# A change to a kernel

A Trainium2 kernel in raw Bass. Each change is traced through the code before it is run; then its result is given, and at the end why.

## The inputs

From the reference program:

~~~python
D_MODEL = 1024
BATCH = 1
SEQ = 512
DEPTH = 1
CHUNK = 64
EPS = 1e-6
SSM_WIDTH = 512
SSM_GROUP = 16
SSM_GROUPS = SSM_WIDTH // SSM_GROUP
SSM_STATE = 64
DT_MIN = 1e-3
DT_MAX = 1e-1
ATT_HEADS = 8
HEAD_DIM = 128
ATT_WIDTH = ATT_HEADS * HEAD_DIM
Q_BLOCK = 128
N_BRANCHES = 2
IN_SPLITS = (
    SSM_WIDTH,
    SSM_WIDTH + ATT_WIDTH,
    SSM_WIDTH + 2 * ATT_WIDTH,
    SSM_WIDTH + 3 * ATT_WIDTH,
    SSM_WIDTH + 3 * ATT_WIDTH + ATT_HEADS,
    SSM_WIDTH + 3 * ATT_WIDTH + ATT_HEADS + D_MODEL,
)
IN_COLS = SSM_WIDTH + 3 * ATT_WIDTH + ATT_HEADS + N_BRANCHES * D_MODEL
PEER_HEADS = 8
PEER_KEYS = 128
PEER_EXPERTS = PEER_KEYS * PEER_KEYS
PEER_QUERY = 256
PEER_HALF = PEER_QUERY // 2
PEER_TOPK = 16
TOKEN_BLOCK = 128
DEPTH_2 = 2
ROPE_THETA = 10000.0
NORM_EPS = 1e-6
A_HEADS = 8
A_NOPE = 64
A_ROPE = 32
A_KV_RANK = 128
A_V_DIM = 64
A_SCALE = (A_NOPE + A_ROPE) ** -0.5
IDX_HEADS = 8
IDX_DIM = 64
TOPK_MAX = 256
B_HEADS = 4
B_QK_DIM = 64
C_HEADS = 16
def setup_inputs(seed=0):
    out = dict(first_inputs(seed))
    for name, value in second_inputs(seed + 1).items():
        if name != "x":
            out[name + "_2"] = value
    return out
def setup_inputs(seed=0):
    import zlib
    import numpy as np
    out = dict(_drawn_inputs(seed))
    spreads = {}
    factors = {'mix_norm_g': 4.815,
     'ssm_a_re': 64.0,
     'ssm_a_im': 3.64,
     'ssm_log_step': 3.778,
     'ssm_b_re': 4.8,
     'ssm_b_im': 4.864,
     'ssm_c_re': 4.852,
     'ssm_c_im': 4.911,
     'q_norm_g': 8.0,
     'k_norm_g': 8.0,
     'ffn_norm_g': 6.378,
     'norm_mix_2': 4.899,
     'norm_ffn_2': 5.333,
     'norm_final_2': 8.112,
     'ev_kv_gain_2': 8.0,
     'ev_lambda_2': 4.304,
     'ev_subln_2': 22.32,
     'od_cmp_pe_2': 12.622}
    for name, (base, spread) in spreads.items():
        noise = np.random.default_rng([zlib.crc32(name.encode()), seed]).standard_normal(out[name].shape)
        drawn = base * np.exp(spread * noise) if base else spread * noise
        out[name] = __import__('jax').numpy.asarray(drawn.astype(out[name].dtype))
    for name, factor in factors.items():
        out[name] = (out[name] * factor).astype(out[name].dtype)
    return out
~~~

## The kernel

This version passes the check below. Parts that the changes do not touch are left out, as marked.

~~~python
import math
from collections import namedtuple
from contextlib import ExitStack, nullcontext
import numpy as np
import concourse.bass as bass
from concourse import mybir
F32 = mybir.dt.float32
BF16 = mybir.dt.bfloat16
F32R = mybir.dt.float32r
U32 = mybir.dt.uint32
ALU = mybir.AluOpType
ACT = mybir.ActivationFunctionType
AX = mybir.AxisListType
P = 128
T = 512
# ... lines 16 to 21 left out
SSM_W, SSM_H, SSM_G, SSM_S = 512, 16, 32, 64
PAIRS = SSM_G // 2
SSM_T = SSM_W // P
FOX_H = 8
PEER_H, PEER_K, TOPK = 8, 128, 16
SLOTS = PEER_H * TOPK
DSA_H, DSA_SEL = 8, T // 4
# ... lines 29 to 50 left out
    def __init__(self, eng, tally, turn=None, per=0, tick=None):
        self.eng, self.tally, self.turn, self.per, self.tick = eng, tally, turn, per, tick
# ... lines 53 to 91 left out
        self.nc, self.ctx, self.ins = nc, ctx, ins
# ... lines 93 to 103 left out
        self.ps = ctx.enter_context(nc.psum_tensor("ps", [P, 8, T], F32))
# ... lines 105 to 112 left out
    def sbuf(self, ctx, name, shape, dt=F32, at_line=False):
        self.names += 1
        gap = -self.used % LINE if at_line else 0
        if gap:
            ctx.enter_context(self.nc.sbuf_tensor(f"gap_{self.names}", [P, gap // 4], F32))
        size = math.prod(shape[1:]) * (2 if dt == BF16 else 4)
        self.used += gap + -(-size // 32) * 32
        return ctx.enter_context(self.nc.sbuf_tensor(f"{name}_{self.names}", shape, dt))
# ... lines 121 to 129 left out
        self.core, self.used = core, core.used
# ... lines 131 to 139 left out
        self.core.used = self.used
    def sbuf(self, name, shape, dt=F32, at_line=False):
        return self.core.sbuf(self.memory, name, shape, dt, at_line)
# ... lines 143 to 145 left out
class Norm:
    def __init__(self, c, ctx, gain, dest, rstd=None, squares=None):
        self.c, self.gain, self.dest = c, gain, dest
# ... lines 149 to 160 left out
    def sum(self, pe):
        for k in range(KD):
            pe.wait_ge(self.squared, k + 1)
            mm = self.c.nc.tensor.matmul(self.c.ps[:, 7, :], self.c.ones[:, :], self.squared_x[:, k, :], start=(k == 0), stop=(k == KD - 1))
        mm.then_inc(self.summed, 1)
        spin(self.c, 6, 30)
        pe.wait_ge(self.rooted, 1)
# ... lines 168 to 194 left out
    def __init__(self, c, ctx, gain, tiles, plain=None):
# ... lines 196 to 238 left out
class Late:
    def __init__(self, c, ctx, wide=True, rows=False):
# ... lines 241 to 243 left out
    def sum(self, pe):
        c = self.c
        if self.rows:
            for t in range(TT):
                mm = c.nc.tensor.matmul(c.ps[:, 6, t:t + 1], c.sum_squares[:, t * P:(t + 1) * P], c.ones[:, 0:1], start=True, stop=True)
            mm.then_inc(self.summed, 1)
        if self.wide:
            c.nc.tensor.matmul(c.ps[:, 7, :], c.ones[:, :], c.sum_squares[:, :], start=True, stop=True).then_inc(self.summed, 1)
# ... lines 252 to 269 left out
class Weights:
    def __init__(self, turns, per_turn, source, kt=KD, parts=1, can_split=2):
        self.turns, self.per_turn, self.source, self.parts = turns, per_turn, source, parts
# ... lines 273 to 280 left out
    def halves(self, c, b):
        of, at = (c.w_halves, b) if b < 2 else (c.more_halves, b - 2)
# ... lines 283 to 299 left out
class SplitAhead:
    def __init__(self, c, ahead, n, pieces=1):
# ... lines 302 to 305 left out
        self.made = 0
# ... lines 307 to 319 left out
    def high(self, act):
        high, _, whole = self.piece(self.made)
        act.wait_ge(*self.w.first_in(self.c, self.made // self.pieces))
        high_half(self.c.nc, high, whole).then_inc(self.c.early_high.sem, 1)
        self.made += 1
    def low(self, eng, of):
        for n in range(self.n):
            eng.wait_ge(self.c.early_high.sem, self.base + n + 1)
            high, low, whole = self.piece(n)
            low_half(of, low, whole, high).then_inc(self.c.early_low.sem, 1)
# ... lines 330 to 371 left out
def projection(c, ctx, w, evacuate, rhs=None, ahead=None, whole=None, before={}, after={}, norm=None, between={}, unrolled=(), alternate=False,
# ... lines 373 to 376 left out
    turns, per_turn, parts = w.turns, w.per_turn, w.parts
    mm_done, bank_free, high, low = (ctx.sem(n) for n in ("mm_done", "bank_free", "high", "low"))
# ... lines 379 to 390 left out
    def turn_loop(eng, body, first=0, last=turns):
# ... lines 392 to 430 left out
    def gpsimd(pool):
        if "pool" in before:
            before["pool"](pool)
        def body(i, first=0):
            for b in range(first, per_turn):
                pool.wait_ge(high, i * per_turn + (b + 1))
                high_of, low_of, raw = w.flat(c, b)
                low_half(nc.gpsimd, low_of, raw, high_of).then_inc(low, 1)
# ... lines 439 to 447 left out
    def tensor(pe):
# ... lines 449 to 455 left out
        def body(i):
            for b in range(per_turn):
                part, bank = b % parts, first_bank + b // parts + (per_turn // parts * (i % 2) if alternate else 0)
# ... lines 459 to 491 left out
    def scalar(act):
        if behind is not None:
            act.sem_inc(mm_done, per_turn)
        def split(i, b):
# ... lines 496 to 499 left out
            high_of, _, raw = w.flat(c, b)
            high_half(nc, high_of, raw).then_inc(high, 1)
# ... lines 502 to 582 left out
def columns(w, turns, per_turn, col0=0):
# ... lines 584 to 590 left out
def project_copy(c, w, dest, ahead=None, before={}, after={}, norm=None, between={}, **more):
    nc = c.nc
    def act(eng, i, wait_tile, bank_free, split):
        for b in range(w.per_turn):
            wait_tile(b)
            nc.scalar.activation(tile_of(dest, i, w.per_turn, b), c.ps[:, b, :], ACT.Copy).then_inc(bank_free, 1)
            split(b)
    project(c, w, {"act": act}, ahead=ahead, before=before, after=after, norm=norm, between=between, **more)
def project_scaled(c, w, dest, ahead=None, before={}):
    nc = c.nc
    assert w.turns == 1
    with c.stage() as ctx:
        copied, scaled = ctx.sem("copied"), ctx.sem("scaled")
        def act(eng, i, wait_tile, bank_free, split):
            for b in range(w.per_turn):
                wait_tile(b)
                nc.scalar.activation(dest[:, b, :], c.ps[:, b, :], ACT.Copy).then_inc(copied, 1)
# ... lines 608 to 610 left out
        def scale(pool):
            for b in range(w.per_turn):
                pool.wait_ge(copied, b + 1)
                nc.gpsimd.tensor_tensor(dest[:, b, :], dest[:, b, :], c.rstd[:, :], ALU.mult).then_inc(scaled, 1)
            pool.wait_ge(scaled, w.per_turn)
        project(c, w, {"act": act}, ahead=ahead, before=before, after={"pool": scale}, ctx=ctx, tail=(6, 30))
def project_add(c, w, dest, rhs, whole=None, ahead=None, before={}, next_gain=None, plain=None, first=None, ctx=None, ready=None, first_bank=0):
# ... lines 618 to 621 left out
    with c.stage() if ctx is None else nullcontext(ctx) as ctx:
        feed = None if next_gain is None else Feed(c, ctx, next_gain, tiles, plain)
        def dve(eng, i, wait_tile, bank_free):
            for b in range(tiles):
                wait_tile(b)
                d = tile_of(dest, i, tiles, b)
# ... lines 628 to 630 left out
        def act(eng, i, wait_tile, bank_free, split):
            for b in range(tiles):
                for part in range(w.parts):
                    split(b * w.parts + part)
# ... lines 635 to 644 left out
        how.update(rhs=rhs, ahead=ahead, whole=whole, unrolled=unrolled if alternate or first is None else "all", alternate=alternate)
# ... lines 646 to 649 left out
def project_swiglu(c, ctx, w, dest, ahead):
# ... lines 651 to 653 left out
    scaled, gated, rescaled, made, dest_high, dest_low = (ctx.sem(n) for n in ("scaled", "gated", "rescaled", "made", "dest_high", "dest_low"))
    def act(eng, i, wait_tile, bank_free, split):
        for j in range(2):
            eng.wait_ge(scaled, i * 2 + (j + 1))
            nc.scalar.activation(gate[:, j, :], gate[:, j, :], ACT.Silu).then_inc(gated, 1)
            split(2 * j)
            eng.wait_ge(made, i * 2 + (j + 1))
            high_half(nc, tile_of(dest.high, i, 2, j), gate[:, j, :]).then_inc(dest_high, 1)
            split(2 * j + 1)
    def dve(eng, i, wait_tile, bank_free):
        v = nc.vector
        for j in range(2):
            wait_tile(2 * j)
            eng.wait_ge(dest_low, i * 2 + (j + 1))
            v.tensor_tensor(gate[:, j, :], c.rstd[:, :], c.ps[:, 2 * j, :], ALU.mult).then_inc(scaled, 1)
            eng.wait_ge(gated, i * 2 + (j + 1))
            eng.sem_inc(bank_free, 1)
            v.tensor_tensor(gate[:, j, :], gate[:, j, :], c.rstd[:, :], ALU.mult).then_inc(rescaled, 1)
            wait_tile(2 * j + 1)
            eng.wait_ge(rescaled, i * 2 + (j + 1))
            v.tensor_tensor(gate[:, j, :], gate[:, j, :], c.ps[:, 2 * j + 1, :], ALU.mult).then_inc(made, 1)
            eng.wait_ge(made, i * 2 + (j + 1))
            eng.sem_inc(bank_free, 1)
            eng.wait_ge(dest_high, i * 2 + (j + 1))
            low_half(v, tile_of(dest.low, i, 2, j), gate[:, j, :], tile_of(dest.high, i, 2, j)).then_inc(dest_low, 1)
    def invert(dve):
        dve.sem_inc(dest_low, 2)
        late.invert(dve)
        late.wait(dve)
    def ready(pe, b, x):
# ... lines 684 to 721 stand in the diff
        if first is None:
            project(c, w, {"act": act, "pe": pe, "dve": dve}, ctx=ctx, **how)
        else:
            project_both(c, first, projection(c, ctx, w, {"act": act, "pe": pe, "dve": dve}, behind=first, own_halves=True, **how))
ROWS_N = 256
class RowWeights:
    per_turn = 2
    def __init__(self, w, outputs, buffers=None, first=ROWS_N):
        self.split, self.split_at, self.can_split = 0, 0, 1
        self.view = w.rearrange("(k p) n -> p k n", p=P)
        pieces = []
        for col, n, name, func in outputs:
# ... lines 734 to 742 left out
        for col, n, dest, func in pieces:
# ... lines 744 to 747 left out
            self.chunks[-1].append((at, col, n, dest, func))
# ... lines 749 to 753 left out
    def columns(self, j):
        return sum(n for _, _, n, _, _ in self.chunks[j])
# ... lines 756 to 776 left out
    def loaded(self, j):
        return self.base[j % 2] + 16 * sum(len(self.chunks[x]) for x in range(j % 2, j + 1, 2))
    def count(self, c):
# ... lines 780 to 782 left out
        for b in range(2):
            c.rows_in[b].n += 16 * sum(len(x) for x in self.chunks[b::2])
        return True
def project_rows(c, w, beside={}, ahead=None, late=None, added=None):
# ... lines 787 to 792 left out
    ctx = c.stage()
    high, low, mm_done, copied, part_copied = (ctx.sem(n) for n in ("rows_high", "rows_low", "rows_done", "rows_copied", "rows_part_copied"))
    w.copied = copied
# ... lines 796 to 800 left out
    with nc.Block() as block:
# ... lines 802 to 850 left out
        def _(act):
# ... lines 852 to 872 left out
            for j in range(n_chunks):
                for t in range(TT):
                    act.wait_ge(mm_done, TT * j + t + 1)
                    for x, (at, _, n, (name, to), func) in enumerate(w.chunks[j][:w.used[j]]):
                        dest, found = w.buffers[name][:, t, to:to + n], c.ps[:, t, at:at + n]
# ... lines 878 to 899 left out
def ffn_weights(w_gate, w_up, w_down):
# ... lines 901 to 904 left out
    def part(i, b):
# ... lines 906 to 908 left out
def ffn(c, weights, next_gain, ahead=None, plain=None):
# ... lines 910 to 912 left out
        first, ready = project_swiglu(c, ctx, w_gate_up, a, w_down)
        project_add(c, w_down, c.xT, a, ahead=ahead, next_gain=next_gain, plain=plain, first=first, ctx=ctx, ready=ready, first_bank=4)
def store_normed(c, gained, out):
    nc = c.nc
    with c.stage() as ctx:
        rows = ctx.sbuf("rows", [P, TT, D])
        late = Late(c, ctx, wide=False, rows=True)
        transposed, copied, stored = ctx.sem("transposed"), [ctx.sem(f"copied{h}") for h in range(2)], ctx.sem("stored")
        out_rows = out[0].rearrange("(t p) d -> p t d", p=P)
        bank = lambda t, h: (2 * t + h) % 6
        with nc.Block() as block:
# ... lines 924 to 934 left out
            def _(act):
                late.root(act)
                late.wait(act)
                for t in range(TT):
                    act.wait_ge(transposed, 2 * t + 1)
                    nc.scalar.activation(rows[:, t, 0:T], c.ps[:, bank(t, 0), :], ACT.Identity, scale=c.rstd_rows[:, t:t + 1]).then_inc(copied[0], 1)
# ... lines 941 to 954 left out
def attention(c, turns, units, scale, staging, sinks, lag=3, whole=None):
# ... lines 956 to 965 left out
    with c.stage() as ctx:
# ... lines 967 to 973 left out
        scaled = ctx.sem("scaled")
# ... lines 975 to 985 left out
        def moved(eng, i, u, t):
            tiles, sem = (act_tiles, pt_act) if t in act_tiles else (dve_tiles, pt_dve)
            eng.wait_ge(sem, i * (n_units * movers) + (u * movers + tiles.index(t) + 1))
        with nc.Block() as block:
            @block.sync
            def _(sp):
                sp.sem_inc(pv_done, n_units)
                def body(i):
                    for s in sorted(slots, key=lambda s: last_user[s]):
                        hold(sp, pv_done, i * n_units + (last_user[s] + 1), c.sp_tick)
                        for dest, source in staging[s](i):
                            sp.dma_start(dest, source).then_inc(staged[s], 16)
# ... lines 998 to 1076 left out
            def _(act):
                def read_out(i, u):
                    act.wait_ge(pv_done, i * n_units + (n_units + u + 1))
                    nc.scalar.activation(sinks[u](i), units[u]["sum"], ACT.Copy).then_inc(o_read, 1)
# ... lines 1081 to 1109 left out
            def _(dve):
                def body(i):
# ... lines 1112 to 1124 left out
                    for s in range(n_steps + lag):
                        if s < n_steps:
# ... lines 1127 to 1132 left out
                            else:
                                top_op.then_inc(scaled, 1)
                                dve.wait_ge(scaled, i * n_steps + (s + 1))
# ... lines 1136 to 1141 left out
def paired_attention(c, pairs, beside=None, spare=None):
# ... lines 1143 to 1160 left out
    with c.stage() as ctx:
# ... lines 1162 to 1166 left out
        turned, moved_act, moved_dve, weighed, o_read = (ctx.sem(x) for x in ("turned", "moved_act", "moved_dve", "weighed", "o_read"))
        def wait_moved(eng, last, engine=None):
# ... lines 1169 to 1181 left out
        with nc.Block() as block:
# ... lines 1183 to 1263 left out
            def _(pool):
                for s, (p, t) in enumerate(steps):
                    for a in range(2):
                        if not on_dve(t, a):
                            pool.wait_ge(summed if mixed else inverted, s + 1)
                            of = probs[s % p_bufs][:, a, 0:width[t]]
                            nc.gpsimd.tensor_scalar(of, of, inverse[:, s % p_bufs, a:a + 1], None, ALU.mult).then_inc(normed_pool, 1)
            @block.vector
            def _(dve):
                v = nc.vector
                def normalise(s):
# ... lines 1275 to 1286 left out
                    if on_dve(t, 1):
                        dve.wait_ge(inverted, s + 1)
                        of = probs[n][:, 1, 0:width[t]]
# ... lines 1290 to 1425 left out
        self.zed, self.exped, self.logged, self.ready, self.summed, self.copied, self.cum_low, self.moved = (
            ctx.sem(n) for n in ("zed", "exped", "logged", "ready", "summed", "copied", "cum_low", "moved"))
# ... lines 1428 to 1438 left out
        self.c.nc.scalar.activation(e, e, ACT.Exp, scale=-1.0).then_inc(self.exped, 1)
# ... lines 1440 to 1464 left out
SPANS = T // PH
# ... lines 1466 to 1476 left out
        self.S = [ctx.sbuf(n, [P, PAIRS, SPANS]) for n in ("s_re", "s_im")]
# ... lines 1478 to 1485 left out
def ssm(c, A, w_u, w_qk, ahead, qkT, ygT, y_dram):
    with c.stage() as ctx:
        tables = SsmTables(ctx, ygT)
        entry(c, A, tables, w_u, w_qk, qkT)
        scan(c, tables, w_qk, ahead, qkT, ygT, y_dram)
class EntryNorm:
    def __init__(self, c, ctx, gain, rows, scaled, squares):
        self.c, self.gain, self.rows, self.scaled = c, gain, rows, scaled
# ... lines 1494 to 1497 left out
        self.gain_in, self.squared, self.rooted, self.inverted, self.scaled_act, self.scaled_dve, self.turned, self.high, self.low = (
            ctx.sem(n) for n in ("gain_in", "squared", "rooted", "inverted", "scaled_act", "scaled_dve", "turned", "x_high", "x_low"))
# ... lines 1500 to 1517 left out
    def sum(self, pe):
        self.turn_given(pe)
        pe.wait_ge(self.masks_set, 2)
        spin(self.c, 7, 16)
        pe.wait_ge(self.scaled_act, 2)
        pe.wait_ge(self.scaled_dve, 2)
        for k in range(KD):
            if k >= 4:
                pe.wait_ge(self.low, k - 3)
            for t in range(TT):
                tr = self.c.nc.tensor.transpose(self.c.ps[:, 4 + k % 4, t * P:(t + 1) * P], self.scaled[:, t, k * P:(k + 1) * P], self.c.ident[:, :])
            tr.then_inc(self.turned, 1)
# ... lines 1530 to 1548 left out
def entry(c, A, tb, w_u, w_qk, room):
    nc = c.nc
    with c.stage() as ctx:
# ... lines 1552 to 1557 left out
        rows, scaled = (room[:, at:at + KD, :].rearrange("p (t two) n -> p t (two n)", two=2) for at in (0, KD))
        norm = EntryNorm(c, ctx, A["mix_norm_g"][0], rows, scaled, tb.product[:, 0:KD, :].rearrange("p q n -> p (q n)"))
        consts_in, param_in, rows_in, c_in, ones_set, masks_set, mag_set, angle, trig, half_set, reached, turned, moved, u_out = (
# ... lines 1561 to 1608 left out
        def parameters(dve):
# ... lines 1610 to 1651 left out
            for n in (1, 2, 4):
                last = [pw(x, n, n + 1).to_broadcast([P, n, PAIRS]) for x in range(2)]
# ... lines 1654 to 1662 left out
        def reach(dve):
# ... lines 1664 to 1675 left out
            made = [tb.reach[:, x, :, :].rearrange("p q (r h) -> p q r h", h=SSM_H) for x in range(2)]
            part = tb.product[:, :, :].rearrange("p q (r h) -> p q r h", h=SSM_H)
# ... lines 1678 to 1709 left out
        def move(act, groups):
            for n in groups:
# ... lines 1712 to 1715 left out
                else:
                    x = n - KD
                    view = bank.rearrange("p (t q two h) -> p two t q h", t=SSM_T, two=2, h=SSM_H)
                    for two in range(2):
                        half = slice(two * SSM_S, (two + 1) * SSM_S)
                        nc.scalar.activation(tb.c[x][half, :, :].rearrange("p (t q) h -> p t q h", t=SSM_T), view[half, two], ACT.Copy,
                                             scale=-1.0 if x else 1.0).then_inc(moved, 1)
# ... lines 1723 to 1744 left out
def scan(c, tb, w_qk, ahead, qkT, ygT, y_dram):
    nc = c.nc
    with c.stage() as ctx:
        carry = [ctx.sbuf(f"carry{x}", [P, PAIRS, P]) for x in range(2)]
        small = [tb.product[:, 4 * x:4 * x + 4, :].rearrange("p q n -> p (q n)").rearrange("p (q n) -> p q n", q=PAIRS) for x in range(4)]
        filled, moved, kernel_done, kernel_out, carried, swept, cleared, diagonal, banded, y_done, y_out, y_saved = (
# ... lines 1751 to 1816 left out
        def sweeps(dve):
# ... lines 1818 to 1822 left out
            made = [carry[x].rearrange("p q (r h) -> p q r h", h=SSM_H) for x in range(2)]
            part = tb.product[:, :, :].rearrange("p q (r h) -> p q r h", h=SSM_H)
# ... lines 1825 to 1835 left out
            def all_step(level, down):
                d = 1 << level
                to, of = (slice(3 * d - 1, SPANS, 2 * d), slice(2 * d - 1, SPANS - d, 2 * d)) if down else (slice(2 * d - 1, SPANS, 2 * d), slice(d - 1, SPANS, 2 * d))
# ... lines 1839 to 1873 left out
        project_copy(c, w_qk, qkT, ahead, ctx=ctx, ahead_by_dve=True, tail=(6, 12), before={"sp": load_u, "dve": sweeps}, after={"sp": lambda sp: sp.wait_ge(y_saved, 16 * 4)},
                     between={1: {"pe": fill, "act": move}, 4: {"act": band}, 6: {"pe": outputs, "act": gelus}})
def merge(c, A, ygT, yg_in, attT, weights, ahead):
    nc = c.nc
    w_merge, w_out = weights
    with c.stage() as ctx:
        mixed = ctx.sbuf("mixed", [P, T])
        sig = ctx.sbuf("sig", [P, 3, T])
        part = ctx.sbuf("part", [P, 2, T])
# ... lines 1883 to 1926 left out
        first = projection(c, ctx, w_merge, {"act": act, "dve": dve, "pe": yg_ready}, [c.h, c.h, yg, yg], w_out, before={"pe": start, "act": yg_high_half, "dve": yg_low_half},
                           after={"dve": lambda eng: eng.wait_ge(mixed_low, KD)})
        project_add(c, w_out, c.xT, mixed_halves, ahead=ahead, first=first, ctx=ctx, ready=ready, first_bank=4)
# ... lines 1930 to 1973 left out
    per_turn = 4
# ... lines 1975 to 2002 left out
class Opening:
    gathers, values = 2, 2
# ... lines 2005 to 2018 left out
class AddRows:
# ... lines 2020 to 2023 left out
        self.turned, self.added, self.squared, self.summed, self.high, self.low = (ctx.sem(n) for n in ("turned", "added", "squared", "summed", "x_high", "x_low"))
        self.rooted, self.inverted, self.spread, self.copied = (ctx.sem(n) for n in ("rstd_rooted", "rstd_inverted", "rstd_spread", "rstd_copied"))
# ... lines 2026 to 2034 left out
    def wait_tile(self, pe, k):
        pe.wait_ge(self.low, k + 1)
# ... lines 2037 to 2049 left out
    def dve(self, dve):
# ... lines 2051 to 2061 left out
        total, of = c.sum_squares[:, :], self.squares
# ... lines 2063 to 2094 left out
HC = 2 * PEER_H
def peer_scores(c, w_query, gain, sub_keys, route, room, ahead):
    nc = c.nc
    per_turn = w_query.per_turn
    with c.stage() as ctx:
# ... lines 2100 to 2103 left out
        keys_in, turned, moved, copied, scored, scores_out, searched = (
# ... lines 2105 to 2107 left out
        quarters = HC // 4
# ... lines 2109 to 2169 left out
CAND_AT = [sum(CAND_ROWS[:i]) for i in range(TOPK)]
CANDS = sum(CAND_ROWS)
CAND_RUNS = [(0, 1), (1, 2), (2, 3), (3, 4), (4, 5), (5, 8), (8, 16)]
class Route:
# ... lines 2174 to 2188 left out
        self.both = ctx.sbuf("both", [P, 3, SLOTS], U32)
        self.at_f = ctx.sbuf("at_f", [P, 2, SLOTS])
        self.key_no = ctx.sbuf("key_no", [P, 2, SLOTS])
        self.tables = ctx.sbuf("tables", [P, 3, TOPK])
        self.keys = ctx.sbuf("keys", [P, PEER_K])
        self.total = ctx.sbuf("total", [P, PEER_H])
        self.tables_in, self.less, self.exped, self.routed = (ctx.sem(n) for n in ("tables_in", "less", "exped", "routed"))
# ... lines 2196 to 2211 left out
    def pairs(self, step, t):
        v = self.c.nc.vector
        pair = self.of_tile(self.top, t)
        for first, last in CAND_RUNS:
            n = CAND_ROWS[first]
            wide = [P, PEER_H, last - first, n]
            to = self.sums[:, :, CAND_AT[first]:CAND_AT[first] + (last - first) * n].rearrange("p h (i j) -> p h i j", j=n)
# ... lines 2219 to 2264 left out
def peer_gates(c, w_early, route, halves, h_row, opening):
# ... lines 2266 to 2281 left out
    with c.stage() as ctx:
# ... lines 2283 to 2292 left out
        keys_set, turned, moved, first_pool, first_dve, second_made, summed, copied = (
# ... lines 2294 to 2299 left out
        with nc.Block() as block:
# ... lines 2301 to 2334 left out
            def _(pool):
# ... lines 2336 to 2350 left out
                pool.wait_ge(route.tables_in, 32)
                for m in range(w_early.split, EARLY_LEAD + 1):
                    u_rest(m)
                pool.wait_ge(moved, 1)
                put(0, 0)
                u_rest(EARLY_LEAD + 1)
                for n in range(DENSE):
                    for group in range(groups):
                        if group + 1 < groups:
                            put(n, group + 1)
                        elif n + 1 < DENSE:
                            pool.wait_ge(moved, n + 2)
# ... lines 2363 to 2371 left out
            def _(pe):
# ... lines 2373 to 2381 left out
                def turn(n):
                    pe.wait_ge(route.routed, n + 1)
                    if n >= 1:
                        pe.wait_ge(moved, n)
                    for x, table in enumerate((route.key_no[:, 0, :], route.key_no[:, 1, :], route.gates[:, :])):
                        tr = nc.tensor.transpose(c.ps[:, 7, x * P:(x + 1) * P], table, c.ident[:, :])
                    tr.then_inc(turned, 1)
# ... lines 2389 to 2424 left out
            def _(act):
# ... lines 2426 to 2436 left out
                def move(n):
                    act.wait_ge(turned, n + 1)
                    if n >= 2:
                        act.wait_ge(summed, (n - 1) * quads)
                    nc.scalar.activation(slots[:, n % 2, :, :], c.ps[:, 7, 0:3 * P].rearrange("p (x k) -> p x k", x=3), ACT.Copy).then_inc(moved, 1)
                def copy(n, q):
# ... lines 2443 to 2447 left out
                    nc.scalar.activation(spread[block_no % 2][:, :, at:at + QUAD].rearrange("p i t -> p t i"),
                                         c.ps[:, q % 4, :].rearrange("p (t i) -> p t i", t=QUAD), ACT.Copy).then_inc(copied, 1)
                act.sem_inc(u_high, w_early.split)
                act.wait_ge(route.tables_in, 32)
                nc.scalar.activation(keys_ps, keys[:, :], ACT.Copy).then_inc(keys_set, 1)
                for m in range(EARLY_LEAD):
                    if m == 2:
                        for x in range(2):
                            act.wait_ge(row_turned, x + 1)
                            nc.scalar.activation(h_row[:, x * T:(x + 1) * T], c.ps[:, x, :], ACT.Copy).then_inc(row_copied, 1)
# ... lines 2458 to 2477 left out
            def _(dve):
                v = nc.vector
                step = Chain(dve, c.dve_step)
                dve.wait_ge(route.tables_in, 32)
# ... lines 2482 to 2497 left out
                for n in range(DENSE):
                    route.pairs(step, n + 1)
                    dve.wait_ge(turned, n + 1)
                    dve.wait_ge(moved, n + 1)
# ... lines 2502 to 2508 left out
def peer_experts(c, uT, uv, route, h_row, ring, room, opening, next_gain, ahead):
# ... lines 2510 to 2520 left out
        ahead = [x for x in (b + 2, b + 3) if late(x)]
# ... lines 2522 to 2527 left out
    with c.stage() as ctx:
# ... lines 2529 to 2543 left out
        idx_set, dotted, acted, scaled, used, zeroed, finished, act_read, dve_read, last_sum = (
            ctx.sem(n) for n in ("idx_set", "dotted", "acted", "scaled", "used", "zeroed", "finished", "act_read", "dve_read", "last_sum"))
# ... lines 2546 to 2553 left out
        with nc.Block() as block:
# ... lines 2555 to 2645 left out
            def _(act):
# ... lines 2647 to 2672 left out
                nc.scalar.activation(result[:, 0, :], c.ps[:, 0:2, :].rearrange("p b n -> p (b n)"), ACT.Copy).then_inc(act_read, 1)
# ... lines 2674 to 2676 left out
                nc.scalar.activation(result[:, 2, 0:T], c.ps[:, 4, :], ACT.Copy).then_inc(act_read, 1)
                act.wait_ge(act_read, 2)
            @block.vector
            def _(dve):
# ... lines 2681 to 2686 left out
                def step(r, b, more):
# ... lines 2688 to 2700 left out
                    v.tensor_tensor_reduce(out=ring[s][:, 0:D], in0=ring[s][:, 0:D], in1=h_row[:, :], scale=1.0, scalar=0.0,
# ... lines 2702 to 2707 left out
                    v.tensor_tensor(weights[:, s:s + 1], acts[:, s:s + 1], route.gates[:, bass.ds(r * PER + b, 1)], ALU.mult).then_inc(scaled, 1)
# ... lines 2709 to 2711 left out
                    dve.wait_ge(scaled, r * PER + (b + 1))
# ... lines 2713 to 2724 left out
def tile_norm(c, ctx, buf, first, tiles, gain, factor, work):
# ... lines 2726 to 2733 left out
    def act_part(act):
        for b in range(tiles):
            act.wait_ge(summed, b + 1)
            nc.scalar.activation(work[:, b, :], c.ps[:, 4 + b, :], ACT.Sqrt, bias=c.eps[:, 0:1], scale=1.0 / P).then_inc(rooted, 1)
# ... lines 2738 to 2743 left out
        step = Chain(dve, c.dve_step)
        dve.wait_ge(gain_in, 16)
        step(nc.vector.tensor_scalar(gains[:, :], gains[:, :], factor, None, ALU.mult))
        for b in range(tiles):
            dve.wait_ge(rooted, b + 1)
            nc.vector.reciprocal(work[:, b, :], work[:, b, :]).then_inc(inverted, 1)
        for b in range(tiles):
            dve.wait_ge(inverted, b + 1)
            tile = buf[:, first + b, :]
            nc.vector.scalar_tensor_tensor(tile, tile, gains[:, 0:1], work[:, b, :], ALU.mult, ALU.mult).then_inc(normed, 1)
        dve.wait_ge(normed, tiles)
    return {"sp": sp_part, "act_first": act_first, "act": act_part, "pe": pe_part, "dve": dve_part}
# ... lines 2756 to 2772 stand in the diff
    view = w.rearrange("(k p) n -> p k n", p=P)
    return [((slice(None), slice(None), slice(r * n, (r + 1) * n)), view[:, :, col:col + n]) for r in range(P // n)]
LAM_INIT = 0.8 - 0.6
A_SCALE = (64 + 32) ** -0.5
EV = dict(nope=0, rope=512, ckv=768, krope=896, iq=928, ik=1440, iw=1504, qb=1512, kb=2024, vb=2536)
def even_weights(A):
    w_in = A["ev_w_in"][0]
    view = w_in.rearrange("(k p) n -> p k n", p=P)
    def in_pieces(col, n):
        wide = P // n
        return [((slice(None), slice(None), slice(x * wide, (x + 1) * wide)), view[:, :, col + x * wide:col + (x + 1) * wide]) for x in range(n)]
    def shared(i, b):
# ... lines 2785 to 2787 left out
    rows = RowWeights(w_in, [(EV["vb"], T, 2, ACT.Copy), (EV["ckv"], P, 0, ACT.Copy), (EV["iw"], DSA_H, 1, ACT.Copy)])
    return dict(rows=rows, qk=columns(w_in, 2, 4, EV["qb"]), shared=Weights(2, 4, shared), nope=columns(w_in, 1, 4, EV["nope"]),
                out=columns(A["ev_w_out"][0], 2, 4))
def even_mix(c, A, w, ahead, oT):
    nc = c.nc
    w_in = A["ev_w_in"][0]
    with c.stage() as ctx:
        vb = ctx.sbuf("vb", [P, TT, T])
        rope = RopeTables(c, ctx, (64, 32))
        tables = rope.of
# ... lines 2798 to 2801 left out
        values = ctx.sbuf("values", [P, TT, DSA_H * 64])
        with c.stage() as choosing:
# ... lines 2804 to 2811 left out
            up = KeysAndValues(c, choosing, A["ev_w_uk"][0], A["ev_w_uv"][0], keysT, knT, values)
            with c.stage() as scoring:
                w["rows"].buffers = [ckv, iw, vb]
                with c.stage() as norming:
                    added = AddRows(c, norming, by_rows(oT), [score[:, t, :] for t in range(TT)] + [knT[:, t, :] for t in range(TT)])
                    project_rows(c, w["rows"], {"sp": lambda sp: (rope.load(sp), lam.load(sp), up.load(sp)), "pe": added.widen, "dve": lambda dve: rope.scale(dve, added)}, w["shared"],
                                 added, added)
                iqT = oT[:, 0:DSA_H // 2, :]
                latents_before, latents_after = latents(c, scoring, A["ev_kv_gain"][0], ckv, keysT)
                dests = [ikT[:, :], krope[:, :], qrT[:, 0, :], qrT[:, 1, :]] + [iqT[:, b, :] for b in range(4)]
                angles = [tables[64], tables[32], tables[32], tables[32]] + [tables[64]] * 4
                scales = [1.0, 1.0, A_SCALE, A_SCALE] + [1.0] * 4
                given = latents_before["dve"]
# ... lines 2825 to 2831 stand in the diff
                work = norming.sbuf("work", [P, DIFF_H, T])
                subln = tile_norm(c, norming, oT, 4, DIFF_H, A["ev_subln"][0], 1.0 - LAM_INIT, work)
                given = subln["dve"]
                subln["dve"] = lambda dve: (search(dve, 0, 2), given(dve), search(dve, 2, None))
                project_scaled(c, w["nope"], qnT, w["out"], before=subln)
        def pair(j):
            half = lambda b: slice(64 * b, 64 * b + 64)
            rows = lambda b: slice(32 * (2 * (j % 2) + b), 32 * (2 * (j % 2) + b) + 32)
            return dict(scores=lambda b: [(qnT[half(b), j, :], knT[half(b), j, :]), (qrT[rows(b), j // 2, :], krope[rows(b), :])],
                        mask=lambda t: add_mask[:, t, 0:P * (t + 1)], v=lambda b, x: values[:, x, (2 * j + b) * 64:(2 * j + b) * 64 + 64], gate=None,
                        out=lambda b: c.ps[half(b), 7, :], first=True, last=True, sink=oT[:, j, :])
        paired_attention(c, [pair(j) for j in range(DSA_H // 2)])
        o_halves = c.halves(ctx, "o", [P, KD, T])
# ... lines 2845 to 2848 left out
        self.lam, self.both, self.dots = (ctx.sbuf(n, shape) for n, shape in (("lam", [P, 4, 64]), ("both", [P, 2, 64]), ("dots", [P, 2])))
# ... lines 2850 to 2866 left out
class KeysAndValues:
    def __init__(self, c, ctx, w_uk, w_uv, keysT, knT, values):
        self.c, self.given, self.keysT, self.knT, self.values = c, (w_uk, w_uv), keysT, knT, values
        self.w_uk, self.w_ukT = (values[:, t, :].rearrange("p (j n) -> p j n", n=P) for t in range(2))
        self.w_uv = values[:, TT - 1, :].rearrange("p (h d) -> p h d", d=64)
        self.up_in, self.turned, self.moved, self.made, self.copied = (ctx.sem(n) for n in ("up_in", "up_turned", "up_moved", "made", "copied"))
# ... lines 2873 to 2876 left out
    def pe(self, pe, part):
        c, mm = self.c, self.c.nc.tensor.matmul
        if part == 0:
# ... lines 2880 to 2882 left out
            tr.then_inc(self.turned, 1)
        elif part == 1:
            pe.wait_ge(self.moved, 1)
            for j in range(4):
                for two in range(2):
                    r = slice(64 * two, 64 * two + 64)
                    made = mm(c.ps[r, self.banks[j], :], self.w_ukT[:, j, r], self.keysT[:, :], start=True, stop=True)
                made.then_inc(self.made, 1)
        else:
            for t in range(TT):
                pe.wait_ge(self.copied, t + 1)
                mm(c.ps[:, self.banks[t], :], self.keysT[:, t * P:(t + 1) * P], self.w_uv[:, :, :].rearrange("p h d -> p (h d)"), start=True, stop=True).then_inc(self.made, 1)
    def act(self, act, part):
        c, copy = self.c, self.c.nc.scalar.activation
        if part == 0:
            act.wait_ge(self.turned, 1)
            copy(self.w_ukT[:, :, :], c.ps[:, 4, :].rearrange("p (j c) -> p j c", j=4), ACT.Copy).then_inc(self.moved, 1)
        elif part == 1:
            for j in range(4):
                act.wait_ge(self.made, j + 1)
                copy(self.knT[:, j, :], c.ps[:, self.banks[j], :], ACT.Copy, scale=A_SCALE).then_inc(self.copied, 1)
        else:
            for t in range(TT):
                act.wait_ge(self.made, 4 + t + 1)
                copy(self.values[:, t, :], c.ps[:, self.banks[t], :], ACT.Copy).then_inc(self.copied, 1)
            act.wait_ge(self.copied, 4 + TT)
def differential(c, w, rope64, vb, oT, lam, score, best, left, add_mask, index):
# ... lines 2910 to 2912 left out
    with c.stage() as ctx:
# ... lines 2914 to 2925 left out
        def beside(dve, s):
# ... lines 2927 to 2940 left out
def latents(c, ctx, gain, ckv, keysT):
# ... lines 2942 to 2945 left out
    gain_in, squared, averaged, inverted, rooted, normed, banks_read, turned, copied = (
        ctx.sem(n) for n in ("gain_in", "squared", "averaged", "inverted", "rooted", "normed", "banks_read", "turned", "copied"))
# ... lines 2948 to 2964 left out
    def turn(pe):
# ... lines 2966 to 2969 left out
        tr.then_inc(turned, 1)
    def copy(act):
        act.sem_inc(banks_read, 1)
        act.wait_ge(turned, 1)
        nc.scalar.activation(keysT[:, :], c.ps[:, 0, :], ACT.Copy).then_inc(copied, 1)
        act.wait_ge(copied, 1)
    return {"sp": sp_part, "act_first": act_first, "act": act_part, "dve": dve_part}, {"pe": turn, "act": copy}
def index_scores(c, ctx, iqT, ikT, iw, score, best, left, up, relus):
# ... lines 2978 to 2982 left out
    made, rectified, summed = ctx.sem("made"), ctx.sem("rectified"), ctx.sem("summed")
    steps = [(t, h) for t in range(1, TT) for h in range(IH)]
    def tensor(pe):
        for n, (t, h) in enumerate(steps):
# ... lines 2987 to 2989 left out
            nc.tensor.matmul(c.ps[:, n % 4, 0:width[t]], iqT[r, h // 2, t * P:(t + 1) * P], ikT[r, 0:width[t]],
                             start=True, stop=True).then_inc(made, 1)
# ... lines 2992 to 2994 left out
    def scalar(act):
        for n, (t, h) in enumerate(steps):
            if n >= 1 and steps[n - 1][1] == IH // 2 + 1:
                up.act(act, t - 1)
            act.wait_ge(made, n + 1)
            if n >= 4:
                act.wait_ge(summed, n - 3)
            nc.scalar.activation(relus[:, n % 4, 0:width[t]], c.ps[:, n % 4, 0:width[t]], ACT.Relu, scale=64 ** -0.5).then_inc(rectified, 1)
    def vector(dve):
# ... lines 3004 to 3006 left out
        for n, (t, h) in enumerate(steps):
# ... lines 3008 to 3014 left out
            if h == IH - 1:
                dve.wait_ge(summed, n + 1)
                last = score[:, t, t * P:(t + 1) * P]
# ... lines 3018 to 3023 left out
def take_best(c, step, score, best, left, tiles, n):
    v = c.nc.vector
    of = [(t, best[:, t, :], left[t], left[t] if n else score[:, t, 0:P * (t + 1)]) for t in tiles]
    for t, eight, after, before in of:
        step.mark(v.max(eight, before))
    step.wait()
    for t, eight, after, before in of:
# ... lines 3031 to 3060 left out
def odd_mix(c, A, w, ahead):
    nc = c.nc
    w_in = A["od_w_in"][0]
    with c.stage() as ctx:
        oT = ctx.sbuf("oT", [P, KD, T])
        with c.stage() as mixing:
# ... lines 3067 to 3073 left out
            def projections(load, vcT, after):
                with c.stage() as inner:
# ... lines 3076 to 3080 left out
                    dests = [qT[:, n, :] for n in range(KD)] + [kT[:, n, :] for n in range(6)] + [vcT[:, n, :] for n in range(2)]
# ... lines 3082 to 3095 left out
def compressed(c, A, w, qT, kT, order, pcT, vcr, key_tokens, projections):
# ... lines 3097 to 3100 left out
    with c.stage() as ctx:
# ... lines 3102 to 3137 left out
        padded, made, biased, hid, spread_done, k_made, k_done, v_made, v_done, pe_turned, pe_moved = (
            ctx.sem(n) for n in ("padded", "made", "biased", "hid", "spread_done", "k_made", "k_done", "v_made", "v_done", "pe_turned", "pe_moved"))
        scored, topped, less, exped, shared, weighed, turned, copied = (
            ctx.sem(n) for n in ("scored", "topped", "less", "exped", "shared", "weighed", "turned", "copied"))
        made_bank, score_bank, turn_bank = (4, 6), (2, 3, 5, 7), (4, 6, 0, 2)
        full = [P, NSA_H, NP]
        with nc.Block() as block:
# ... lines 3145 to 3165 left out
            def _(pe):
# ... lines 3167 to 3170 left out
                for z in range(2):
# ... lines 3172 to 3177 left out
                    mm.then_inc(made, 1)
# ... lines 3179 to 3193 left out
                for t in range(TT):
# ... lines 3195 to 3197 left out
                    tr.then_inc(turned, 1)
                    spin(c, score_bank[1], 4)
            @block.scalar
            def _(act):
                copy_tokens(act, value_tokens, vcT, 1, 1)
                for z in range(2):
# ... lines 3204 to 3208 left out
                    nc.scalar.activation(tokens[z][:, 4, 0:2 * PAIRS_L:2], c.ps[:, 1, z * PAIRS_L:(z + 1) * PAIRS_L], ACT.Copy).then_inc(pe_moved, 1)
# ... lines 3210 to 3212 left out
                for z in range(2):
                    act.wait_ge(made, z + 1)
                    nc.scalar.activation(pe_bias[:, z:z + 1], c.ps[:, made_bank[z], 4 * CMP_N:4 * CMP_N + 1], ACT.Copy).then_inc(biased, 1)
# ... lines 3216 to 3220 left out
                for b in range(2):
                    nc.scalar.activation(kc_pairs[half(b), :, b, :], c.ps[half(b), 0, 0:2 * NP].rearrange("p (i n) -> p i n", i=2), ACT.Copy).then_inc(k_done, 1)
# ... lines 3223 to 3226 left out
                nc.scalar.activation(vcr[:, :, :], c.ps[:, 1, 0:P].rearrange("p (i d) -> p i d", i=2), ACT.Copy).then_inc(v_done, 1)
                for t in range(TT):
                    act.wait_ge(turned, t + 1)
                    nc.scalar.activation(pcT[:, :, t * P:(t + 1) * P], c.ps[:, turn_bank[t], :].rearrange("p (m q) -> p m q", m=4), ACT.Copy).then_inc(copied, 1)
# ... lines 3231 to 3261 left out
def nsa_attention(c, qT, kT, vs, vw, order, pcT, vcr, oT):
    TILES = NSA_HPG
    def pair(i, j, kind):
        half = lambda b: slice(64 * b, 64 * b + 64)
        tile = TILES * i + j
        made = dict(scores=lambda b: [(qT[half(b), tile, :], kT[half(b), i + 2 + 2 * kind, :])], mask=None,
                    v=lambda b, x: (vs, vw)[kind][:, x, i * P + 64 * b:i * P + 64 * b + 64],
                    gate=lambda t: order[:, t, 1 + kind, 2 * tile:2 * tile + 2],
                    out=lambda b: c.ps[half(b), 7, :], first=kind == 0, last=kind == 1, sink=oT[:, tile, :] if kind else None)
        if kind == 0:
            rows = lambda b: slice(32 * (2 * (j % 2) + b), 32 * (2 * (j % 2) + b) + 32)
            made["add"] = lambda b: (vcr[rows(b), i, :], pcT[rows(b), 2 * i + j // 2, :])
        return made
# ... lines 3275 to 3278 left out
          "od_w_in od_cmp_pe od_cmp_w1 od_cmp_w2 od_w_out ffn_w_gate ffn_w_up ffn_w_down").split()
def constants():
    row, token = np.arange(P), np.arange(T)
    made = {
        "c_ident": np.eye(P),
        "c_causal": np.where(row[None] <= row[:, None], 0.0, NEG),
        "c_minus_tri": np.where(row[:, None] <= token[None], -1.0, 0.0),
        "c_cands": np.tile(np.stack([CAND_AT, PEER_K * np.diff(CAND_AT, prepend=0), np.arange(TOPK)]), (P, 1, 1)),
        "c_keys": np.tile(np.arange(PEER_K), (P, 1)),
    }
    for dim in (32, 64):
        rates = (10000.0 ** (-np.arange(0, dim, 2) / dim)).astype(np.float32)
# ... lines 3291 to 3296 stand in the diff
            swap[r - dim // 2 if second else r + dim // 2, r] = 1.0 if second else -1.0
        made[f"c_swap{dim}"] = swap
    block = np.arange(CMP_N + 1)
    query = np.arange(TT)[None, :, None] * P + row[:, None, None]
    seen = (block * CMP_STRIDE + CMP_LEN - 1 <= query) & (block < CMP_N)
    made["c_cmp_add"], made["c_cmp_seen"] = np.where(seen, 0.0, NEG), seen
    return {name: table.astype(np.float32) for name, table in made.items()}
def build(nc, ins, out):
    with ExitStack() as ctx:
        c = Core(nc, ctx, ins)
        w_query = columns(ins["peer_w_query"][0], PEER_H // 2, 4)
        w_even, w_odd = even_weights(ins), odd_weights(ins)
# ... lines 3309 to 3318 left out
def kernel(**inputs):
# ... lines 3320 to 3324 left out
    arrays["peer_uv"] = np.concatenate([np.asarray(inputs["peer_u"])[0], np.asarray(inputs["peer_v"])[0]], axis=1)
    arrays["peer_uT"] = np.asarray(inputs["peer_u"])[0].reshape(CHUNKS, P, KD, P).transpose(0, 3, 2, 1).reshape(CHUNKS, P, D)
    arrays.update(constants())
    arrays = {name: np.ascontiguousarray(a) for name, a in arrays.items()}
# ... lines 3329 to 3334 left out
~~~

## The check

Each version is built for the chip and then run in the instruction-level simulator with its race detector on. The run must end, and the outputs must be finite and agree with the reference within bounds. A version can fail by a data race, a semaphore race, a deadlock, NaN or inf, wrong values, a read of memory that it has not written, or a refusal by the build. The simulator fills memory that was never written with NaN and refuses most reads of bytes that still belong to an earlier tile.

## Change 1, to the kernel above

~~~diff
--- before.py
+++ after.py
@@ -684,38 +684,50 @@
         pe.wait_ge(dest_low, 2 + x + 1)
     return projection(c, ctx, w, {"act": act, "dve": dve}, ahead=ahead, before={"act": late.root, "dve": invert}, between={1: {}}, behind_tile={(0, 0): late.sum},
                       after={"dve": lambda eng: eng.wait_ge(dest_low, 2 * w.turns + 2)}), ready
-def project_rope(c, w, tables, scales, dest, ahead=None, before={}, after={}, beside=None, unturned=None, first=None):
+def project_rope(c, w, tables, scales, dest, ahead=None, before={}, after={}, beside=None, unturned=None, first=None, dims=None):
     nc = c.nc
     per_turn = w.per_turn
     with c.stage() as ctx:
-        raw = ctx.sbuf("raw", [P, per_turn, T])
-        part = ctx.sbuf("part", [P, 2, T])
+        moved = ctx.sbuf("moved", [P, per_turn, T])
         copied, swapped, scaled = ctx.sem("copied"), ctx.sem("swapped"), ctx.sem("scaled")
         table = tables if callable(tables) else lambda i, b: tables[b]
         turned = lambda i, b: unturned is None or i * per_turn + b < unturned
+        by_pe = lambda i, b: dims is not None and dims[i * per_turn + b] != 64
+        swaps_before = lambda i, b: sum(by_pe(0, x) for x in range(i * per_turn + b)) if dims is not None else 0
+        quarters = [(slice(32 * q, 32 * q + 32), slice(32 * (q ^ 1), 32 * (q ^ 1) + 32)) for q in range(4)]
         def act(eng, i, wait_tile, bank_free, split):
             for b in range(per_turn):
                 wait_tile(b)
                 if turned(i, b):
-                    nc.scalar.activation(raw[:, b, :], c.ps[:, b, :], ACT.Copy).then_inc(copied, 1)
+                    if by_pe(i, b):
+                        nc.scalar.activation(moved[:, b, :], c.ps[:, b, :], ACT.Copy).then_inc(copied, 1)
+                    else:
+                        for to, of in quarters:
+                            last = nc.scalar.activation(moved[to, b, :], c.ps[of, b, :], ACT.Copy)
+                        last.then_inc(copied, 1)
                 split(b)
         def pe(eng, i, b, bank_free):
-            if not turned(i, b):
+            if not turned(i, b) or not by_pe(i, b):
                 return
             eng.wait_ge(copied, i * per_turn + (b + 1))
-            nc.tensor.matmul(c.ps[:, 4 + b, :], table(i, b)[0][:, :], raw[:, b, :], start=True, stop=True).then_inc(swapped, 1)
+            nc.tensor.matmul(c.ps[:, 4 + b, :], table(i, b)[2][:, :], moved[:, b, :], start=True, stop=True).then_inc(swapped, 1)
         def dve(eng, i, wait_tile, bank_free):
             for b in range(per_turn):
+                wait_tile(b)
                 if not turned(i, b):
-                    wait_tile(b)
                     nc.vector.tensor_tensor(dest(i, b), c.ps[:, b, :], c.rstd[:, :], ALU.mult).then_inc(bank_free, 1)
                     continue
                 scale = scales(i, b) if callable(scales) else scales[b]
-                eng.wait_ge(swapped, i * per_turn + (b + 1))
-                nc.vector.scalar_tensor_tensor(dest(i, b), c.ps[:, b, :], scale, table(i, b)[1][:, :], ALU.mult, ALU.mult).then_inc(scaled, 1)
-                nc.vector.scalar_tensor_tensor(part[:, b % 2, :], c.ps[:, 4 + b, :], scale, table(i, b)[2][:, :], ALU.mult, ALU.mult).then_inc(scaled, 1)
+                nc.vector.scalar_tensor_tensor(dest(i, b), c.ps[:, b, :], scale, table(i, b)[0][:, :], ALU.mult, ALU.mult).then_inc(scaled, 1)
+                if by_pe(i, b):
+                    eng.wait_ge(swapped, swaps_before(i, b) + 1)
+                    other = c.ps[:, 4 + b, :]
+                else:
+                    eng.wait_ge(copied, i * per_turn + (b + 1))
+                    other = moved[:, b, :]
+                nc.vector.scalar_tensor_tensor(moved[:, b, :], other, scale, table(i, b)[1][:, :], ALU.mult, ALU.mult).then_inc(scaled, 1)
                 eng.wait_ge(scaled, i * (2 * per_turn) + (2 * b + 2))
-                nc.vector.tensor_tensor(dest(i, b), dest(i, b), part[:, b % 2, :], ALU.add).then_inc(bank_free, 1)
+                nc.vector.tensor_tensor(dest(i, b), dest(i, b), moved[:, b, :], ALU.add).then_inc(bank_free, 1)
                 if beside is not None:
                     beside(eng, i * per_turn + b)
         how = dict(ahead=ahead, before=before, after=after, unrolled=("all" if unturned is not None else () if beside is None else ("dve",)))
@@ -2756,17 +2768,17 @@
 class RopeTables:
     def __init__(self, c, ctx, dims):
         self.c, self.dims = c, dims
-        self.of = {dim: (ctx.sbuf("swap", [P, P]), ctx.sbuf("cos", [P, T]), ctx.sbuf("sin", [P, T])) for dim in dims}
+        self.of = {dim: (ctx.sbuf("cos", [P, T]), ctx.sbuf("sin", [P, T]), *([ctx.sbuf("swap", [P, P])] if dim != 64 else [])) for dim in dims}
         self.tables_in, self.scaled = ctx.sem("tables_in"), ctx.sem("tables_scaled")
     def load(self, sp):
         for dim in self.dims:
-            for table, name in zip(self.of[dim], ("swap", "cos", "sin")):
+            for table, name in zip(self.of[dim], ("cos", "sin", "swap")):
                 sp.dma_start(table[:, :], self.c.ins[f"c_{name}{dim}"]).then_inc(self.tables_in, 16)
     def scale(self, dve, late):
-        dve.wait_ge(self.tables_in, 48 * len(self.dims))
+        dve.wait_ge(self.tables_in, 16 * sum(len(tables) for tables in self.of.values()))
         late.wait_wide(dve)
         for dim in self.dims:
-            for table in self.of[dim][1:]:
+            for table in self.of[dim][0:2]:
                 self.c.nc.vector.tensor_tensor(table[:, :], table[:, :], self.c.rstd[:, :], ALU.mult).then_inc(self.scaled, 1)
         dve.wait_ge(self.scaled, 2 * len(self.dims))
 def repeated(w, col, n):
@@ -2825,7 +2837,7 @@
                 latents_before["dve"] = lambda dve: (lam.dve(dve), given(dve))
                 latents_before["act_zero"] = lam.act
                 project_rope(c, w["shared"], lambda i, b: angles[4 * i + b], lambda i, b: scales[4 * i + b], lambda i, b: dests[4 * i + b], w["qk"],
-                             latents_before, latents_after, unturned=len(dests))
+                             latents_before, latents_after, unturned=len(dests), dims=[64 if of is tables[64] else 32 for of in angles])
             search = differential(c, w, tables[64], vb, oT, lam, score, best, left, add_mask, lambda ctx: index_scores(c, ctx, iqT, ikT, iw, score, best, left, up, oT[:, 4:8, :]))
             qnT = oT[:, 0:DSA_H // 2, :]
             with c.stage() as norming:
@@ -3291,6 +3303,9 @@
         angles = (token.astype(np.float32)[:, None] * rates[None]).T
         made[f"c_cos{dim}"] = np.tile(np.cos(angles), (P // dim * 2, 1))
         made[f"c_sin{dim}"] = np.tile(np.sin(angles), (P // dim * 2, 1))
+        if dim == 64:
+            made["c_sin64"] *= np.where(row % dim < dim // 2, -1.0, 1.0)[:, None]
+            continue
         swap = np.zeros((P, P))
         for r in range(P):
             second = r % dim >= dim // 2
~~~

### Trace

1. The diff, hunk by hunk.
- `project_rope`: `raw` and `part` become one buffer `moved` [P, per_turn, T]. New are `dims`, `by_pe`, `swaps_before` and `quarters`. ScalarE copies bank b into `moved` whole (32-wide tiles) or in four swapped 32-partition pieces (all others). PE matmuls into bank 4+b only for `by_pe` tiles, using `table[2]`. VectorE calls `wait_tile(b)` for every tile, and its waits on `swapped` and `copied` move below its first read of bank b. Semaphores: `copied`, `swapped`, `scaled`, `bank_free`.
- `RopeTables`: order becomes (cos, sin, swap), with no swap for 64. The `tables_in` count and the scaled slice change.
- `even_mix`: passes `dims`.
- `constants`: `c_sin64` takes a sign per row, and `c_swap64` is no longer made.

2. `dims` and `by_pe` in `even_mix`. `angles` gives dims = [64, 32, 32, 32, 64, 64, 64, 64], with `Weights(2, 4, shared)`, so per_turn = 4. `by_pe` is true for tiles 1, 2, 3. `unturned` = 8, so all tiles are turned and the loops are unrolled "all", which makes `i` a Python integer for the list index. In calls without `dims`, `dims is not None` is false and short-circuits before indexing, so a register `i` is never used as a list index.

3. Count of `swapped`. `swaps_before(0,1)` sums `by_pe(0,0)` = 0, so the wait is 1. For (0,2) it is 2, for (0,3) it is 3. PE increments once each for tiles 1, 2, 3, reaching 1, 2, 3. Turn 1 has no wait on `swapped`. The counts meet.

4. Count of `copied`. Every turned tile increments once, either on the whole copy or on `last`. Tile (i,b) brings it to 4i+b+1: 1 for (0,0), 5 for (1,0), 8 for (1,3). Both PE and VectorE wait on `i * per_turn + (b + 1)`, which matches. The increment sits on the fourth quarter copy only. The Trainium skill, "PSUM — Partial Sum Buffer", says ScalarE's queue is strict FIFO and that an increment attached to an engine instruction fires on its completion. It does not say the three earlier copies complete first, so that point stays open and ranks below what follows.

5. Values of the 64-wide path. `quarters` gives q=0: rows 0–31 from 32–63; q=1: rows 32–63 from 0–31; likewise 64–95 and 96–127. The removed swap matrix gave row r the value −x[r+32] in the first half (`r % 64 < 32`) and +x[r−32] in the second. Now `moved` holds x[r+32] and x[r−32] unsigned, and `c_sin64` is −sin on rows with `row % 64 < 32`, +sin elsewhere. The products are identical. All partition starts are 0, 32, 64 or 96 with 32 partitions each. Input and output starts differ; the Trainium skill does not say ScalarE refuses that, and no printed line shows a refusal.

6. Tables. Dims (64, 32) give 2 + 3 = 5 DMAs, and the wait is 16 × 5 = 80. `zip` stops after two names for 64, so `c_swap64` is never requested. `[0:2]` is cos and sin, giving 4 increments against `2 * len(self.dims)` = 4. `table[0]`, `table[1]` and `table[2]` match the new order. Whether `differential` or `odd_mix` index the tables elsewhere is in lines left out.

7. Operands. The second `scalar_tensor_tensor` either reads `moved[:, b, :]` and writes it exactly in place, with sin as a second SBUF input starting at partition 0, or reads one PSUM input and one SBUF input. Both forms are legal. `dest += moved` waits for `scaled` ≥ 8i+2b+2, which is 2 at (0,0) and 16 at (1,3), covering both producers. SBUF use falls by `part` (4 KiB per partition) and one swap table.

8. Reuse of `moved`. Can VectorE overwrite `moved[:, b, :]` while PE still reads it? The write follows `wait_ge(swapped, ...)`, set by that matmul's completion, which closes it. Can ScalarE's turn-1 copy overwrite `moved[:, b, :]` under the turn-0 add? That add carries `then_inc(bank_free, 1)`, and ScalarE's `wait_tile(b)` waits for the matmul into bank b. The PE's wait on `bank_free` is in lines left out; by name it gates that matmul.

9. Removed waits. Before, the first VectorE read of `c.ps[:, b, :]` stood behind `eng.wait_ge(swapped, i * per_turn + (b + 1))`. `swapped` came from a matmul behind `wait_ge(copied, ...)`, so ScalarE's copy out of bank b had completed before VectorE touched that bank. That chain is gone.

10. Tile (0,0) now. PE finishes bank 0 and raises `mm_done`. ScalarE passes `wait_tile(0)` and issues four copies from `c.ps[of, 0, :]`, each 32 partitions × 512 columns. VectorE passes its own `wait_tile(0)` and issues `scalar_tensor_tensor(dest, c.ps[:, 0, :], scale, table[0], ...)` over all 128 partitions. Its `eng.wait_ge(copied, 1)` comes only after that instruction. No semaphore lies between the two engines' reads of bank 0, and every quadrant ScalarE reads is one VectorE reads.

11. Are two reads harmless? The Trainium skill, "PSUM — Partial Sum Buffer", states that two engines on the same bank and quadrant at once collide, a ScalarE read against a VectorE read included, and that colliding readers mostly get wrong data. The suspicion follows through to a bank conflict.

12. Other tiles. At (0,1), ScalarE copies `c.ps[:, 1, :]` whole while VectorE reads it before `wait_ge(swapped, 1)`. Has VectorE learned `copied` ≥ 2 earlier? Its last wait was `copied` ≥ 1 at (0,0), so no. At (1,0) it knows `swapped` ≥ 3, which implies `copied` ≥ 4, not 5. At (1,3) it knows 7, not 8. Each tile is unordered in the same way.

13. Deadlock. VectorE waits on `copied`, which ScalarE raises after `wait_tile(b)` without waiting on VectorE for the same tile. `split(b)` follows the copy. The printed lines form no cycle.

14. Forecast. Counts, signs and table order hold, and the printed lines give no build refusal. The unordered ScalarE and VectorE reads of PSUM bank b are present on every turned tile, whatever the schedule, and are met first at the first tile of the first `project_rope` call. That ranks above the open point of step 4, which is also a data race. The version is expected to fail with a PSUM bank conflict.

Verdict before the run: it fails with a data race (chance of passing: 10 in 100).

### Result

The version failed with a data race.

~~~text
PsumBankConflict: PSUM bank conflict (core 0): Activation READ(ps) and the earlier DVE READ(ps) both use PSUM bank 0, partitions 32-63, and nothing orders them: the earlier instruction is DVE instruction #2353 and engine Activation is only synchronized with DVE instructions through #2348.
Prior Instruction I-12727 : DVE TensorScalarPtr wait:S[mm_done_390]>=5 out=[dt.float32@add_mask_334_set:[[1024, 128], [1, 512]]] in=[dt.float32@ps_set:[[4096, 128], [1, 512]], 1, dt.float32@cos_327_set:[[512, 128], [1, 512]]] op0=AluOpType.mult reverse0=False op1=AluOpType.mult reverse1=False apply_transpose=False is_tensor_scalar_addr=False is_scalar_tensor_tensor=True is_tensor_tensor_scan=False negate_second_output=False  update:S[scaled_389]++1
Current Instruction I-12649 : ACT Activation wait:S[mm_done_390]>=5 out=[dt.float32@moved_386_set:[[2048, 32], [1, 512]]] in=[dt.float32@ps_set+131072:[[4096, 32], [1, 512]], 0, 1, 0] func=ActivationFunctionType.Copy 
~~~

## Trying a fix

Steps 9 to 12 found this. The DVE TensorScalarPtr reads bank 0 whole behind `mm_done` alone; the Activation, also behind `mm_done` alone, is quarter q = 0, whose offset 131072 = 32 × 4096 gives partitions 32-63. The repair puts the `copied` wait before VectorE's first bank read on every turned tile.

~~~diff
--- before.py
+++ after.py
@@ -719,4 +719,5 @@
                     continue
                 scale = scales(i, b) if callable(scales) else scales[b]
+                eng.wait_ge(copied, i * per_turn + (b + 1))
                 nc.vector.scalar_tensor_tensor(dest(i, b), c.ps[:, b, :], scale, table(i, b)[0][:, :], ALU.mult, ALU.mult).then_inc(scaled, 1)
                 if by_pe(i, b):
@@ -724,5 +725,4 @@
                     other = c.ps[:, 4 + b, :]
                 else:
-                    eng.wait_ge(copied, i * per_turn + (b + 1))
                     other = moved[:, b, :]
                 nc.vector.scalar_tensor_tensor(moved[:, b, :], other, scale, table(i, b)[1][:, :], ALU.mult, ALU.mult).then_inc(scaled, 1)
~~~

ScalarE raises `copied` once per turned tile, so the wait is met and puts every quarter or whole copy before VectorE touches bank b. `bank_free` then covers ScalarE's read too. The `swapped` wait still guards bank 4+b and `moved`. ScalarE needs nothing from VectorE for the same tile, so no printed cycle arises. The remaining risk is the increment on the fourth quarter alone, or a later fault in left-out lines that this one hid. Chance of passing: 85 in 100.

The patched version passed the check.

The run confirms that the printed waits now order the two reads; the patched version was not run on a chip. The patch cures the fault and keeps the whole change. It gives up only the overlap of VectorE's first read with ScalarE's copy of the same bank; that read may still overlap PE's swap. ScalarE could instead wait on `scaled` before it copies, with its own count. The first `wait_tile(b)` is now redundant on turned tiles.

## Why change 1 failed

The rule comes from the Trainium skill, "PSUM — Partial Sum Buffer": two engines may not use one bank and quadrant at once, reads against reads included. Before the change, VectorE's first read stood behind `wait_ge(swapped, ...)`, raised by a matmul behind `wait_ge(copied, ...)`, so ScalarE had already left the bank. On a chip colliding readers mostly get wrong data, and `PSUM_COLLISION` is raised, when the reads overlap.

The trace in hindsight. The forecast was right, and by the real cause; steps 9 to 11 decided it and hold. Step 1 is loose in one point: VectorE's wait on `copied` is new, and only its wait on `swapped` moved. The failing tile is likely (0,0): `mm_done` ≥ 5 fits it if `mm_done` is raised by `per_turn` at the start, as the printed `act.sem_inc(mm_done, per_turn)` does when `behind is not None`. The count in `wait_tile` is in left-out lines. The output `add_mask` in the message points to `even_mix`, which fits the place that step 14 names, the first tile of the first call. Step 8 rested on a PE wait in left-out lines, and step 6 left other users of the tables unseen. The patched version keeps the increment on `last` (step 4) and the copies that shift partitions (step 5), so the build and the simulator accept both; that settles nothing about the chip.

To carry over. When a change moves or removes the wait in front of an engine's first access to a PSUM bank, check whether that wait was what ordered it after another engine's access to the same bank and quadrant, a read after a read included. Two readers that wait only on the matmul's semaphore are not ordered against each other.
